# A change to a kernel

A Trainium2 kernel in Tile. Each change is traced through the code before it is run; then its result is given, and at the end why.

## The inputs

From the reference program:

~~~python
D_MODEL = 1024
BATCH = 1
SEQ = 512
DEPTH = 2
CHUNK = 64
HEAD_DIM = 64
SWA_HEADS = 8
SWA_KV_HEADS = 2
SWA_GROUP = SWA_HEADS // SWA_KV_HEADS
SWA_WINDOW = 128
SWA_WIN_CHUNKS = (SWA_WINDOW + CHUNK - 1) // CHUNK
RWKV_HEADS = 4
RWKV_W_RANK = 64
RWKV_A_RANK = 64
RWKV_G_RANK = 128
RWKV_GN_EPS = 64e-5
FOX_HEADS = 4
FOX_BLOCK = 128
DSA_HEADS = 4
IDX_HEADS = 4
IDX_DIM = 64
DSA_TOPK_MAX = 256
DSA_BLOCK = 128
D_FF = 2816
N_EXPERTS = 8
TOP_K = 2
D_FF_EXPERT = 1408
N_DENSE = (DEPTH + 1) // 2
N_MOE = DEPTH // 2
N_BRANCHES = 4
DN_ALPHA = (2 * DEPTH) ** 0.25
DN_BETA = (8 * DEPTH) ** -0.25
LN_EPS = 1e-5
ATTN_SCALE = HEAD_DIM ** -0.5
IDX_SCALE = IDX_DIM ** -0.5
IDX_W_SCALE = IDX_HEADS ** -0.5
SWA_Q = SWA_HEADS * HEAD_DIM
SWA_KV = SWA_KV_HEADS * HEAD_DIM
RWKV_W = RWKV_HEADS * HEAD_DIM
FOX_W = FOX_HEADS * HEAD_DIM
DSA_W = DSA_HEADS * HEAD_DIM
MIX_WIDTHS = (SWA_Q, RWKV_W, FOX_W, DSA_W)
MIX_WIDTH = SWA_Q + RWKV_W + FOX_W + DSA_W
D_IN = sum(IN_GROUPS)
~~~

The reference program's inputs, by name, type and shape:

~~~text
x: float32 [1, 512, 1024]
w_in: float32 [2, 1024, 7368]
swa_sinks: float32 [2, 8]
rwkv_mu: float32 [2, 1024]
rwkv_w0: float32 [2, 256]
rwkv_w_up: float32 [2, 64, 256]
rwkv_a0: float32 [2, 256]
rwkv_a_up: float32 [2, 64, 256]
rwkv_g_up: float32 [2, 128, 256]
rwkv_k_k: float32 [2, 256]
rwkv_k_a: float32 [2, 256]
rwkv_r_k: float32 [2, 4, 64]
rwkv_gn_g: float32 [2, 256]
rwkv_gn_b: float32 [2, 256]
fox_f_bias: float32 [2, 4]
gate_bias: float32 [2, 4, 1024]
w_branch: float32 [2, 1280, 1024]
w_out: float32 [2, 1024, 1024]
ln_g: float32 [2, 2, 1024]
ln_b: float32 [2, 2, 1024]
ffn_w1: float32 [1, 1024, 2816]
ffn_w3: float32 [1, 1024, 2816]
ffn_w2: float32 [1, 2816, 1024]
router_w: float32 [1, 1024, 8]
router_b: float32 [1, 8]
exp_w1: float32 [1, 8, 1024, 1408]
exp_w3: float32 [1, 8, 1024, 1408]
exp_w2: float32 [1, 8, 1408, 1024]
~~~

## The kernel

This version passes the check below. Parts that the changes do not touch are left out, as marked.

~~~python
import math
from contextlib import ExitStack
import numpy as np
import concourse.bass as bass
import concourse.tile as tile
from concourse import mybir
F32 = mybir.dt.float32
F32R = mybir.dt.float32r
BF16 = mybir.dt.bfloat16
I32 = mybir.dt.int32
AF = mybir.ActivationFunctionType
OP = mybir.AluOpType
AX = mybir.AxisListType
PSUM = bass.MemoryType.PSUM
P = 128
T = 512
D = 1024
KB = D // P
TB = T // P
FF = 2816
FB = FF // P
NE = 8
FE = 1408
EB = FE // P
C = 64
NCH = T // C
ALPHA = math.sqrt(2.0)
NEG = -1.0e30
REPL = -3.4e38
INADM = -3.0e38
SWA0, RWKV0, FOX0, DSA0, GATE0 = 0, 768, 1792, 2564, 3272
TAGS = dict(rw=26, qk=10, o=12, pt=7, v=4, x=8, lc=4)
WBUFS = (2, 3)
MBUFS = dict(wraw=4, whi=3, wlo=3)
NS = 160
NR = 3
HOT = 1000000
PTAGS = dict(mm=3, s=1, t=1, o=1, r=1, y=1)
VC_SWA, VC_FOX, VC_F, VC_DSA, VC_WI = 0, 128, 384, 388, 452
NVC = 456
# ... lines 41 to 47 stand in the diff
        self.pp = ctx.enter_context(tc.tile_pool(name="pp", bufs=2, space=PSUM))
        with tc.tile_pool(name="tmpc", bufs=1) as tp:
            self.consts(tp)
        self.scope = ctx.enter_context(ExitStack())
        self.vec = self.scope.enter_context(tc.tile_pool(name="vec", bufs=1))
        self.sp = self.scope.enter_context(tc.tile_pool(name="sp", bufs=2))
        self.rf = self.scope.enter_context(tc.tile_pool(name="rf", bufs=1))
    def tap(self, name, ap):
        if name in self.taps:
            self.nc.sync.dma_start(self.taps[name], ap)
    def ps(self, tag):
        return self.pp.tile([P, 512], F32, name="ps_" + tag, tag=tag, bufs=PTAGS[tag])
    def bt(self, tag, dt=F32):
        return self.rf.tile([P, T], dt, name="bt_" + tag, tag=tag, bufs=TAGS[tag])
    def raw(self):
        return self.wp.tile([P, 1024], F32, name="wraw", tag="wraw", bufs=WBUFS[0])
    def split(self, src, n, tag="w"):
        nc = self.nc
        hi = self.wp.tile([P, 1024], F32R, name="whi", tag="whi", bufs=WBUFS[1])
        lo = self.wp.tile([P, 1024], F32R, name="wlo", tag="wlo", bufs=WBUFS[1])
        shp = src.shape
        h, l = hi[:, :n], lo[:, :n]
# ... lines 70 to 72 left out
        with self.tc.high_priority():
            nc.scalar.copy(h, src)
            nc.vector.tensor_sub(l, src, h.bitcast(F32))
        return h, l
    def load_w(self, src, k, n):
        raw = self.raw()[:, :k * n].rearrange("p (k c) -> p k c", k=k)
        with self.tc.high_priority():
            self.nc.sync.dma_start(raw, src.rearrange("(k p) c -> p k c", p=P))
        return self.split(raw, k * n)
    def mm3(self, ps, wh, wl, xh, xl, start, stop):
        mm = self.nc.tensor.matmul
        mm(ps, wh, xh, start=start, stop=False)
        mm(ps, wh, xl, start=False, stop=False)
        mm(ps, wl, xh, start=False, stop=stop)
    def consts(self, tp):
# ... lines 88 to 90 left out
        nc.gpsimd.affine_select(self.ident, self.ident, pattern=[[1, P]], base=0, channel_multiplier=-1,
# ... lines 92 to 100 left out
        nc.gpsimd.affine_select(self.m_causal, self.m_causal, pattern=[[-1, P]], base=0, channel_multiplier=1,
                                compare_op=OP.is_ge, fill=NEG)
        self.tri = cp.tile([P, P], F32, name="tri")
        nc.vector.memset(self.tri, 1.0)
        nc.gpsimd.affine_select(self.tri, self.tri, pattern=[[1, P]], base=0, channel_multiplier=-1,
                                compare_op=OP.is_ge, fill=0.0)
# ... lines 107 to 112 left out
        for half in range(2):
# ... lines 114 to 123 left out
        for par in range(2):
            for r in range(2):
                s = self.m_rw[64 * r:64 * r + 64, par, :]
                ac = 0 if par == 0 else 1
                for cb in range(2):
                    strict = cb == ac
                    sub = s[:, 64 * cb:64 * cb + 64]
                    nc.gpsimd.affine_select(sub, sub, pattern=[[1, 64]], base=-1 if strict else 0,
                                            channel_multiplier=-1, compare_op=OP.is_ge, fill=0.0)
# ... lines 133 to 144 left out
        nc.gpsimd.iota(ii, pattern=[[0, 1]], base=0, channel_multiplier=1)
        nc.gpsimd.iota(jj, pattern=[[1, 64]], base=0, channel_multiplier=0)
# ... lines 147 to 159 left out
        for l in range(6):
            nc.vector.tensor_scalar(t, jqf[:, 0, l], -1.0, 1.0, op0=OP.mult, op1=OP.add)
            nc.vector.tensor_scalar(t, t, iqf[:, 0, l:l + 1], None, op0=OP.mult)
            nc.vector.scalar_tensor_tensor(self.lev[:, l], jqf[:, 1, l], iqf[:, 1, l:l + 1], t,
                                           op0=OP.is_equal, op1=OP.mult)
        self.lev0t = cp.tile([P, 64], F32, name="lev0t")
        nc.vector.tensor_scalar(t, iqf[:, 0, 0:1].to_broadcast([P, 64]), -1.0, 1.0, op0=OP.mult, op1=OP.add)
        nc.vector.tensor_mul(t, t, jqf[:, 0, 0])
        nc.vector.scalar_tensor_tensor(self.lev0t, jqf[:, 1, 0], iqf[:, 1, 0:1], t, op0=OP.is_equal, op1=OP.mult)
# ... lines 169 to 173 left out
    def load_x(self, src):
        self.x = []
        for tb in range(TB):
            xt = [self.bt(self.xtag), self.bt(self.xtag)]
            for h in range(2):
                self.nc.sync.dma_start(xt[h], src[tb * P:(tb + 1) * P, h * 512:(h + 1) * 512])
            self.x.append(xt)
    def store_x(self, tb, dst):
        for h in range(2):
            self.nc.sync.dma_start(dst[tb * P:(tb + 1) * P, h * 512:(h + 1) * 512], self.x[tb][h])
    def new_xt(self):
        self.xh = self.xp.tile([P, KB, T], F32R, name="xh", tag="xh")
        self.xl = self.xp.tile([P, KB, T], F32R, name="xl", tag="xl")
    def transpose_x(self, tb, tags=("mm", "s")):
        nc = self.nc
        ts = slice(tb * P, (tb + 1) * P)
        for hf in range(2):
            pt = self.ps(tags[hf])
            for j in range(4):
                nc.tensor.transpose(pt[:, j * P:(j + 1) * P], self.x[tb][hf][:, j * P:(j + 1) * P], self.ident)
            p3 = pt.rearrange("p (a b) -> p a b", a=4)
            h = self.xh[:, hf * 4:hf * 4 + 4, ts]
            nc.scalar.copy(h, p3)
            nc.vector.tensor_sub(self.xl[:, hf * 4:hf * 4 + 4, ts], p3, h.bitcast(F32))
    def ln_consts(self, layer, which):
        nc = self.nc
        out = []
        for n in ("ln_g", "ln_b"):
            t = [self.bt(self.ctag), self.bt(self.ctag)]
            for h in range(2):
                nc.sync.dma_start(t[h], self.I[n][layer, which:which + 1, h * 512:(h + 1) * 512].to_broadcast([P, 512]))
            out.append(t)
        return out
    def stats(self, tb, half):
# ... lines 208 to 214 stand in the diff
        nc.vector.bn_aggr(mv, self.st[tb].rearrange("p a b -> p (a b)"))
# ... lines 216 to 221 stand in the diff
            nc.vector.scalar_tensor_tensor(x[h], x[h], rs, b[h], op0=OP.mult, op1=OP.add)
    def load_vecs(self, layer):
        nc, I = self.nc, self.I
        rows = self.bt("pt")[0:64, 0:P]
        self.vo = {}
        r = 0
        nc.vector.memset(rows, 0.0)
        for name, src in (("mu", I["rwkv_mu"][layer]), ("w0", I["rwkv_w0"][layer]), ("a0", I["rwkv_a0"][layer]),
                          ("k_k", I["rwkv_k_k"][layer]), ("k_a", I["rwkv_k_a"][layer]),
                          ("r_k", I["rwkv_r_k"][layer].rearrange("h d -> (h d)")),
                          ("gb", I["gate_bias"][layer].rearrange("i d -> (i d)"))):
            n = src.shape[0] // P
            nc.sync.dma_start(rows[r:r + n, :], src.rearrange("(n p) -> n p", p=P))
            self.vo[name] = r
            r += n
        pt = self.ps("r")
        nc.tensor.transpose(pt[:, 0:64], rows, self.ident[0:64, 0:64])
        self.V = self.vec.tile([P, 64], F32, name="V", tag="V")
        nc.vector.tensor_copy(self.V, pt[:, 0:64])
# ... lines 241 to 243 left out
        nc.vector.tensor_scalar(self.V1[:, m:m + 8], self.V[:, m:m + 8], -1.0, 1.0, op0=OP.mult, op1=OP.add)
        self.nsink = self.vec.tile([P, 8], F32, name="nsink", tag="nsink")
        nc.sync.dma_start(self.nsink, I["swa_sinks"][layer:layer + 1, :].to_broadcast([P, 8]))
        nc.vector.tensor_scalar(self.nsink, self.nsink, -1.0, None, op0=OP.mult)
        self.fb = self.vec.tile([P, 4], F32, name="fb", tag="fb")
        nc.sync.dma_start(self.fb, I["fox_f_bias"][layer:layer + 1, :].to_broadcast([P, 4]))
        self.gn = self.vec.tile([P, 2, 256], F32, name="gn", tag="gn")
        nc.sync.dma_start(self.gn[:, 0], I["rwkv_gn_g"][layer:layer + 1, :].to_broadcast([P, 256]))
        nc.sync.dma_start(self.gn[:, 1], I["rwkv_gn_b"][layer:layer + 1, :].to_broadcast([P, 256]))
        self.wa_up = self.vec.tile([P, 256], F32, name="wa_up", tag="wa_up")
        nc.sync.dma_start(self.wa_up[0:64], I["rwkv_w_up"][layer])
        nc.sync.dma_start(self.wa_up[64:128], I["rwkv_a_up"][layer])
        self.g_up = self.vec.tile([P, 256], F32, name="g_up", tag="g_up")
        nc.sync.dma_start(self.g_up, I["rwkv_g_up"][layer])
    def vcol(self, name, g, half=False):
        t = self.V1 if half else self.V
        return t[:, self.vo[name] + g:self.vo[name] + g + 1]
    def load_cols(self, layer, pieces):
        raw = self.raw().rearrange("p (k c) -> p k c", k=KB)
        o = 0
        with self.tc.high_priority():
# ... lines 265 to 271 left out
        ps = self.ps("mm")
# ... lines 273 to 310 left out
    def v_proj(self, layer):
        nc, I = self.nc, self.I
        accs = [self.ps(t) for t in ("s", "t", "o", "mm")]
        w = I["w_in"][layer]
        for q in range(4):
            raw = self.raw()[:, :2 * NVC].rearrange("p (k c) -> p k c", k=2)
# ... lines 317 to 322 left out
            for kk in range(2):
                k = q * 2 + kk
                for tb in range(TB):
                    ts = slice(tb * P, (tb + 1) * P)
# ... lines 327 to 332 left out
        for tb in range(TB):
# ... lines 334 to 337 left out
    def attend(self, s3, nh, nk, nsink=None):
# ... lines 339 to 341 left out
        nm = mx[:, 2:2 + nh]
# ... lines 343 to 360 left out
        pt = self.ps("t")
# ... lines 362 to 370 left out
    def quad(self, b, nk, logits, kblocks, vcol, o, nsink=None):
# ... lines 372 to 391 left out
        ts = slice(b * P, (b + 1) * P)
        for g in range(2):
            self.put_o(o[g], ts, ot[:, g * P:(g + 1) * P])
    def new_o(self, key, tag="o"):
        self.o[key] = self.bt(tag, F32R), self.bt(tag, F32R)
        return self.o[key]
    def put_o(self, o, ts, ps):
        hi, lo = o
# ... lines 400 to 421 left out
        for tb in range(TB):
# ... lines 423 to 429 left out
        for off in (0, 32):
            nc.vector.tensor_sub(lf[:, :, off:off + 4], z[:, 0], z[:, 1])
        cps = self.ps("s")
        for tb in range(TB):
# ... lines 434 to 440 left out
        nc.scalar.activation(cx, cps, AF.Copy, scale=-8.0)
# ... lines 442 to 507 left out
    def rwkv_prep(self, g, r, k, wa, th, bonus):
# ... lines 509 to 517 left out
        for tb in range(TB):
# ... lines 519 to 526 left out
        for tb in range(TB):
# ... lines 528 to 531 left out
        ps = self.ps("r")
        nc.tensor.matmul(ps, self.wa_up[0:64, gs], th[0:64], start=True, stop=True)
        lw = self.bt("rw")
        nc.scalar.activation(lw, ps, AF.Tanh, scale=0.5, bias=self.vcol("w0", g, True))
        nc.vector.tensor_scalar(lw, lw, -0.5 * c, -0.5 * c, op0=OP.mult, op1=OP.add)
        ps = self.ps("r")
        nc.tensor.matmul(ps, self.wa_up[64:128, gs], wa[64:128], start=True, stop=True)
        a = self.bt("rw")
        nc.scalar.activation(a, ps, AF.Tanh, scale=0.5, bias=self.vcol("a0", g, True))
        nc.vector.tensor_scalar(a, a, 0.5, 0.5, op0=OP.mult, op1=OP.add)
        L, e_cur = self.bt("rw"), self.bt("rw")
        for tb in range(TB):
            ts = slice(tb * P, (tb + 1) * P)
# ... lines 545 to 549 left out
        nc.scalar.activation(e_neg, L, AF.Exp, scale=-1.0)
# ... lines 551 to 557 left out
        for q in range(2):
            for par in range(2):
                rows = slice(64 * par, 64 * par + 64)
                s0, s1 = (0, 1) if par == 0 else (1, 0)
                cs = slice(4 * q, 4 * q + 4)
# ... lines 563 to 566 left out
        for tb in range(TB):
# ... lines 568 to 571 left out
    def rwkv(self, layer, pr):
# ... lines 573 to 583 left out
        nc.scalar.activation(gl, gl, AF.Tanh, scale=0.5)
# ... lines 585 to 593 left out
        for tb in range(TB):
            ts = slice(tb * P, (tb + 1) * P)
# ... lines 596 to 600 left out
            for half in range(2):
                src = slice(64 * half, 64 * half + 64)
# ... lines 603 to 613 left out
        for c0 in (0, 4):
# ... lines 615 to 701 left out
            for tb in (c0 // 2, c0 // 2 + 1):
                yps = self.ps("y")
                for half in range(2):
                    ch = 2 * tb + half
                    yr = slice(64 * half, 64 * half + 64)
# ... lines 707 to 717 left out
                    for g in range(2):
                        for par in range(2):
                            rows = slice(64 * par, 64 * par + 64)
                            h = 2 * g + par
                            rs = ARt[g][ch // 4][:, ch % 4, 1 - par]
# ... lines 723 to 744 left out
                ts = slice(tb * P, (tb + 1) * P)
# ... lines 746 to 748 left out
                st = bp.tile([P, 4, 6], F32, name="gst", tag="gst", bufs=2)
                mv = bp.tile([P, 4, 2], F32, name="gmv", tag="gmv", bufs=2)
# ... lines 751 to 753 left out
                rs = bp.tile([P, 4], F32, name="grs", tag="grs", bufs=2)
# ... lines 755 to 776 left out
        ps = self.proj_b(layer, (GATE0 + i * D + c * P, P))
# ... lines 778 to 781 left out
    def merge(self, layer):
        tc, nc, I = self.tc, self.nc, self.I
# ... lines 784 to 792 left out
        for n, (name, i, nkb, r0) in enumerate(order):
            wb = I["w_branch"][layer, r0:r0 + nkb * P, :]
            oh = [self.o[(name, k)][0] for k in range(nkb)]
# ... lines 796 to 803 left out
                ps = self.ps("mm")
# ... lines 805 to 818 left out
        if layer == 1:
            self.scope.close()
            self.xtag, self.ctag = "x", "lc"
            self.sp = self.rf = self.ctx.enter_context(tc.tile_pool(name="mp", bufs=1))
        self.proj_a(lambda k0, nk, c0: I["w_out"][layer, k0 * P:(k0 + nk) * P, c0:c0 + 512], KB,
                    lambda k, ts: (mh[k][:, ts], ml[k][:, ts]), layer, 0)
    def proj_a(self, wsrc, nk, lhs, layer, which):
# ... lines 826 to 829 left out
        def mm(acc, k, tb, h, l):
            ah, al = lhs(k, slice(tb * P, (tb + 1) * P))
            nc.tensor.matmul(acc, ah, h, start=k == 0, stop=False)
            nc.tensor.matmul(acc, ah, l, start=False, stop=False)
            nc.tensor.matmul(acc, al, h, start=False, stop=k == nk - 1)
        def take(tb, half, acc):
            xs = self.x[tb][half]
            nc.vector.scalar_tensor_tensor(xs, xs, ALPHA, acc, op0=OP.mult, op1=OP.add)
            self.stats(tb, half)
        for half in range(2):
# ... lines 840 to 864 left out
    def hot(self):
        return self.tc.high_priority(HOT)
# ... lines 867 to 871 left out
    def after(self, layer, which, tb):
        self.store_x(tb, self.xs[layer * 2 + which])
# ... lines 874 to 877 left out
        if f"x{layer}{which}_{tb}" in self.taps:
            for h in range(2):
                self.nc.sync.dma_start(self.taps[f"x{layer}{which}_{tb}"][:, h * 512:h * 512 + 512], self.x[tb][h])
    def hidden(self, w1, w3, nf):
        nc = self.nc
        gh, gl = [], []
        for f in range(nf):
                pss = []
                for w in (w1, w3):
                    h, l = self.load_w(w[:, f * P:(f + 1) * P], KB, P)
                    ps = self.ps("mm")
                    for k in range(KB):
                        self.mm3(ps, h[:, k], l[:, k], self.xh[:, k], self.xl[:, k], k == 0, k == KB - 1)
                    pss.append(ps)
                s = self.bt("pt")
                nc.scalar.activation(s, pss[0], AF.Silu)
                nc.vector.tensor_mul(s, s, pss[1])
                a, b = [self.bt("rw" if i < 26 else "qk" if i < 36 else "o", F32R) for i in (2 * f, 2 * f + 1)]
                nc.scalar.copy(a, s)
                nc.vector.tensor_sub(b, s, a.bitcast(F32))
                gh.append(a)
                gl.append(b)
        return gh, gl
    def ffn(self):
        I = self.I
        gh, gl = self.hidden(I["ffn_w1"][0], I["ffn_w3"][0], FB)
        self.proj_a(lambda k0, nk, c0: I["ffn_w2"][0, k0 * P:(k0 + nk) * P, c0:c0 + 512], FB,
                    lambda k, ts: (gh[k][:, ts], gl[k][:, ts]), 0, 1)
    def moe_raw(self):
        i = self.nraw = getattr(self, "nraw", -1) + 1
        return self.alt("wraw", i, WBUFS[0], F32)
    def alt(self, tag, i, nb, dt):
        n = nb + MBUFS[tag]
        if i % n < nb:
            return self.wp.tile([P, 1024], dt, name=tag, tag=tag, bufs=nb)
        return self.rf.tile([P, 1024], dt, name="m" + tag, tag="m" + tag, bufs=MBUFS[tag])
    def moe_split(self, src):
        nc = self.nc
        i = self.nsp = getattr(self, "nsp", -1) + 1
        hi = self.alt("whi", i, WBUFS[1], F32R)
        lo = self.alt("wlo", i, WBUFS[1], F32R)
        n = src.shape[-1]
        with self.tc.high_priority():
            nc.scalar.copy(hi[:, :n], src)
            nc.vector.tensor_sub(lo[:, :n], src, hi[:, :n].bitcast(F32))
        return hi, lo
    def route_begin(self):
        nc, I, mp = self.nc, self.I, self.rf
        self.rw = mp.tile([P, KB, NE], F32, name="rwt")
        nc.sync.dma_start(self.rw, I["router_w"][0].rearrange("(k p) e -> p k e", p=P))
        self.rb = mp.tile([P, NE], F32, name="rb")
        nc.sync.dma_start(self.rb, I["router_b"][0:1, :].to_broadcast([P, NE]))
        it = lambda name, shape, pat, base, cm: (mp.tile([P] + shape, F32, name=name), pat, base, cm)
        self.num = {}
        for name, n, pat, base, cm in (("e", NE, [[1, NE]], 0, 0), ("s", NS, [[1, NS]], 0, 0),
                                       ("t", TB, [[P, TB]], 0, 1)):
            t = mp.tile([P, n], F32, name="num_" + name)
            nc.gpsimd.iota(t, pattern=pat, base=base, channel_multiplier=cm, allow_small_or_imprecise_dtypes=True)
            self.num[name] = t
        new = lambda name, shape: mp.tile([P] + shape, F32, name=name)
        self.tris = mp.tile([P, P], BF16, name="tris")
        nc.vector.memset(self.tris, 1.0)
        nc.gpsimd.affine_select(self.tris, self.tris, pattern=[[1, P]], base=-1, channel_multiplier=-1,
                                compare_op=OP.is_ge, fill=0.0)
        self.ones2 = mp.tile([P, P], BF16, name="ones2")
# ... lines 943 to 949 stand in the diff
                       allow_small_or_imprecise_dtypes=True)
        self.top = new("top", [TB, 8])
        self.idx = mp.tile([P, TB, 8], mybir.dt.uint32, name="idx")
        self.idf = new("idf", [TB, 2])
        self.oh = new("oh", [2, TB, NE])
        self.M = mp.tile([P, TB, NE], BF16, name="M")
        self.cum = new("cum", [TB, NE])
        self.rank = new("rank", [TB, NE])
    def route_tb(self, tb):
        nc, mp = self.nc, self.rf
        xT = mp.tile([P, KB, P], F32, name="xT", tag="xg", bufs=2)
        for hf in range(2):
            pt = self.ps("mm")
            for j in range(4):
                nc.tensor.transpose(pt[:, j * P:(j + 1) * P], self.x[tb][hf][:, j * P:(j + 1) * P], self.ident)
            p3 = pt.rearrange("p (a b) -> p a b", a=4)
            (nc.vector.tensor_copy if hf else nc.scalar.copy)(xT[:, hf * 4:hf * 4 + 4], p3)
        ps = self.ps("r")
        for k in range(KB):
            nc.tensor.matmul(ps[:, 0:NE], xT[:, k], self.rw[:, k], start=k == 0, stop=k == KB - 1)
        lg = mp.tile([P, NE], F32, name="lg", tag="lg", bufs=2)
        nc.vector.tensor_add(lg, ps[:, 0:NE], self.rb)
        nc.vector.max(self.top[:, tb], lg)
        nc.vector.max_index(self.idx[:, tb], self.top[:, tb], lg)
        nc.vector.tensor_copy(self.idf[:, tb], self.idx[:, tb, 0:2])
        for j in range(2):
            nc.vector.tensor_scalar(self.oh[:, j, tb], self.num["e"], self.idf[:, tb, j:j + 1], None, op0=OP.is_equal)
        nc.vector.tensor_add(self.M[:, tb], self.oh[:, 0, tb], self.oh[:, 1, tb])
        ps = self.ps("y")
        for b in range(tb + 1):
            nc.tensor.matmul(ps[:, 0:NE], self.tris if b == tb else self.ones2, self.M[:, b], start=b == 0, stop=b == tb)
        nc.vector.tensor_copy(self.cum[:, tb], ps[:, 0:NE])
        nc.vector.scalar_tensor_tensor(self.rank[:, tb], ps[:, 0:NE], 1.0, self.M[:, tb], op0=OP.add, op1=OP.mult)
    def dispatch(self):
        nc, mp = self.nc, self.rf
# ... lines 985 to 991 stand in the diff
        for e in range(NE):
            oh = mp.tile([P, TB, NS], BF16, name="ohs", tag="ohs", bufs=3)
            for tb in range(TB):
                nc.vector.tensor_scalar(oh[:, tb], self.sb, self.rank[:, tb, e:e + 1], None, op0=OP.is_equal)
            for tb in range(TB):
                nc.tensor.matmul(p2[:, e], oh[:, tb, 0:P], self.pb[:, tb], start=tb == 0, stop=tb == TB - 1,
                                 skip_group_check=True)
            r = 32 * (e % 4)
            for tb in range(TB):
                nc.tensor.matmul(p2[r:r + 32, 8 + e // 4], oh[:, tb, P:NS], self.pb[:, tb], start=tb == 0,
                                 stop=tb == TB - 1, skip_group_check=True)
            if e == 0:
                number(0, 1)
                self.tokens(0)
            if e == 3:
                number(1, 4)
                number(8, 9)
                self.more_tokens(0)
# ... lines 1010 to 1015 stand in the diff
                                          in_offset=bass.IndirectOffsetOnAxis(ap=col, axis=0))
        return t
    def tokens(self, e):
        nc = self.nc
        g = self.gather(self.xsrc, self.tok[:, e:e + 1], "xg")
        self.turn_rows(g, e % 2)
    def turn_rows(self, g, i):
        nc = self.nc
        for hf in range(2):
            pt = self.ps("ry"[hf])
            for j in range(4):
                nc.tensor.transpose(pt[:, j * P:(j + 1) * P], g[:, (hf * 4 + j) * P:(hf * 4 + j + 1) * P], self.ident)
            p3 = pt.rearrange("p (a b) -> p a b", a=4)
            h = self.xe[:, i, 0, hf * 4:hf * 4 + 4]
            nc.scalar.copy(h, p3)
            nc.vector.tensor_sub(self.xe[:, i, 1, hf * 4:hf * 4 + 4], p3, h.bitcast(F32))
    def more_tokens(self, q):
        nc = self.nc
        g = self.gather(self.xsrc, self.tok[:, 8 + q:9 + q], "xo")
        self.xo = self.rf.tile([P, KB, P], F32, name="xo", tag="xo", bufs=1)
        for hf in range(2):
            pt = self.ps("ry"[hf])
            for j in range(4):
                nc.tensor.transpose(pt[:, j * P:(j + 1) * P], g[:, (hf * 4 + j) * P:(hf * 4 + j + 1) * P], self.ident)
            p3 = pt.rearrange("p (a b) -> p a b", a=4)
            (nc.vector.tensor_copy if hf else nc.scalar.copy)(self.xo[:, hf * 4:hf * 4 + 4], p3)
    def triple(self):
        i = self.ntr = getattr(self, "ntr", -1) + 1
        return [self.ps(t) for t in (("mm", "mm", "mm") if i % 2 == 0 else ("s", "t", "o"))]
    def mm3x(self, ps, ah, al, wh, wl, start, stop):
        mm = self.nc.tensor.matmul
# ... lines 1047 to 1068 stand in the diff
                    mm(ps[:, :n], xh[:, k], a, start=k == 0, stop=False)
                    mm(ps[:, :n], xh[:, k], b, start=False, stop=False)
                    mm(ps[:, :n], xl[:, k], a, start=False, stop=k == KB - 1)
                raws.append(r3)
            for i in range(2):
                for j in range(2):
                    q = 32 * (2 * i + j)
                    mm(po[q:q + 32, :n], self.xo[:, k0 + i, r:r + 32], raws[j][:, i], start=k0 == 0,
                       stop=k0 == KB - 2, skip_group_check=True)
        g = self.rf.tile([P, 512], F32, name="g", tag="g", bufs=3)
        with self.tc.high_priority():
            nc.scalar.activation(g[:, :n], pa[:, :n], AF.Silu)
            nc.vector.tensor_mul(g[:, :n], g[:, :n], pb[:, :n])
            go = self.rf.tile([P, 512], F32, name="go", tag="go", bufs=2)
            nc.scalar.copy(go[:, :n], po[:, :n])
        return g, go, c, n
    def turn_main(self, g, c, n, gt):
        nc = self.nc
        nb = n // P
        pt = self.ps("r")
        for j in range(nb):
            nc.tensor.transpose(pt[:, j * P:(j + 1) * P], g[:, j * P:(j + 1) * P], self.ident)
        p3 = pt[:, :n].rearrange("p (a b) -> p a b", a=nb)
        h = gt[:, 0, c * 4:c * 4 + nb]
        with self.tc.high_priority():
            nc.scalar.copy(h, p3)
            nc.vector.tensor_sub(gt[:, 1, c * 4:c * 4 + nb], p3, h.bitcast(F32))
    def turn(self, st):
        nc = self.nc
        g, go, c, n = st
        nb = n // P
        gt, gto = self.gT
        self.turn_main(g, c, n, gt)
        pt = self.ps("y")
        for j in range(nb):
            nc.tensor.matmul(pt[:, j * 64:(j + 1) * 64], go[:, j * P:(j + 1) * P], self.ident64, start=True, stop=True)
        p3 = pt[:, :nb * 64].rearrange("p (a b) -> p a b", a=nb)
        o = gto[:, c * 4:c * 4 + nb]
        with self.tc.high_priority():
            nc.scalar.activation(o, p3[:, :, 0:32], AF.Silu)
            nc.vector.tensor_mul(o, o, p3[:, :, 32:64])
    def new_gT(self):
        self.gT = (self.rf.tile([P, 2, EB, P], F32R, name="gt", tag="gt", bufs=2),
                   self.rf.tile([P, EB, 32], F32, name="gto", tag="gto", bufs=2))
    def down(self, e, gT):
        nc, I = self.nc, self.I
        mm = nc.tensor.matmul
        gt, gto = gT
        p0, p1, po = self.triple()
        for f0 in range(0, EB, 2):
            fs = range(f0, min(EB, f0 + 2))
            raws = []
            for f in fs:
                raw = self.moe_raw()
                with self.tc.high_priority():
                    nc.sync.dma_start(raw, I["exp_w2"][0, e, f * P:(f + 1) * P, :])
                h, l = self.moe_split(raw)
                for hf, ps in enumerate((p0, p1)):
                    a, b = h[:, hf * 512:(hf + 1) * 512], l[:, hf * 512:(hf + 1) * 512]
                    mm(ps, gt[:, 0, f], a, start=f == 0, stop=False)
                    mm(ps, gt[:, 0, f], b, start=False, stop=False)
                    mm(ps, gt[:, 1, f], a, start=False, stop=f == EB - 1)
                raws.append(raw)
            for f, raw in zip(fs, raws):
                for hf in range(2):
# ... lines 1134 to 1139 stand in the diff
            nc.scalar.copy(y[:, 0:512], p0)
            nc.vector.tensor_copy(y[:, 512:], p1)
            nc.gpsimd.dma_start(self.Y[e * P:(e + 1) * P, :], y)
            nc.scalar.copy(yo, po)
        return yo
    def down_more(self, e, yo):
        nc = self.nc
        ps = self.ps("y")
# ... lines 1148 to 1154 stand in the diff
        tc, nc, I, mp = self.tc, self.nc, self.I, self.rf
        mm = nc.tensor.matmul
        new = lambda name, shape, dt=F32: mp.tile([P] + shape, dt, name=name)
        nt = NE * NR
        ps = self.ps("r")
        for b in range(TB):
            mm(ps[:, 0:NE], self.ones2, self.M[:, b], start=b == 0, stop=b == TB - 1)
        cnt = new("cnt", [NE])
        nc.vector.tensor_copy(cnt, ps[:, 0:NE])
        mx = new("cmax", [1])
        nc.vector.tensor_reduce(mx, cnt, op=OP.max, axis=AX.X)
        mxi = new("cmaxi", [1], I32)
        nc.vector.tensor_copy(mxi, mx)
        most = nc.values_load(mxi[0:1, 0:1], min_val=0, max_val=T)
        with tc.If(most > NS):
            num = mp.tile([P, T], F32, name="num_f", tag="g", bufs=3)
            nc.gpsimd.iota(num, pattern=[[1, T]], base=0, channel_multiplier=0, allow_small_or_imprecise_dtypes=True)
            need = new("need", [NE, NR])
            for j in range(NR):
                nc.vector.tensor_scalar(need[:, :, j], cnt, float(-NS - P * j), None, op0=OP.add)
            nc.vector.tensor_scalar(need, need, 0.0, None, op0=OP.max)
            needi = new("needi", [NE, NR], I32)
            nc.vector.tensor_copy(needi, need)
            d_need = dp.tile([1, nt], I32, name="d_need")
            nc.sync.dma_start(d_need, needi[0:1].rearrange("p e j -> p (e j)"))
            tk = self.ps("y")
            for e in range(NE):
                for j in range(NR):
                    oh = mp.tile([P, TB, P], F32, name="ohr", tag="go", bufs=2)
                    nc.vector.scalar_tensor_tensor(oh[:, :, 0:P], num[:, None, 0:P].to_broadcast([P, TB, P]),
                                                   float(1 + NS + P * j),
                                                   self.rank[:, :, e:e + 1].to_broadcast([P, TB, P]), op0=OP.add,
                                                   op1=OP.is_equal)
                    q = e * NR + j
                    for b in range(TB):
                        mm(tk[:, q:q + 1], oh[:, b, 0:P], self.num["t"][:, b:b + 1], start=b == 0, stop=False,
                           skip_group_check=True)
                        mm(tk[:, q:q + 1], oh[:, b, 0:P], self.ones, start=False, stop=b == TB - 1,
                           skip_group_check=True)
            tf = new("tf", [nt])
            nc.vector.tensor_scalar(tf, tk[:, 0:nt], -1.0, None, op0=OP.add)
            t0 = new("t0", [nt])
            nc.vector.tensor_scalar(t0, tf, 0.0, None, op0=OP.max)
# ... lines 1198 to 1219 left out
    def rest_tile(self, e, q, d_tf, d_ti, d_cw, num):
        tc, nc, I, mp = self.tc, self.nc, self.I, self.rf
        mm = nc.tensor.matmul
        new = lambda name, shape, dt=F32: mp.tile([P] + shape, dt, name=name)
        tf, ti, cw = new("q_tf", [1]), new("q_ti", [1], I32), new("q_cw", [TB])
# ... lines 1225 to 1227 left out
        self.turn_rows(self.gather(self.xsrc, ti, "xg"), 0)
        xh, xl = self.xe[:, 0, 0], self.xe[:, 0, 1]
        gt = mp.tile([P, 2, EB, P], F32R, name="gt", tag="gt", bufs=2)
        for c in range(3):
            n = min(512, FE - c * 512)
            cs = slice(c * 512, c * 512 + n)
            pa, pb, _ = self.triple()
            for w, ps in ((I["exp_w1"], pa), (I["exp_w3"], pb)):
                for k0 in range(0, KB, 2):
                    raw = self.moe_raw()[:, :2 * n]
                    for i in range(2):
                        k = k0 + i
                        nc.sync.dma_start(raw[:, i * n:(i + 1) * n],
                                          w[0, bass.ds(e, 1), k * P:(k + 1) * P, cs].rearrange("o p c -> p (o c)"))
                    h, l = self.moe_split(raw)
                    for i in range(2):
                        k = k0 + i
                        a, b = h[:, i * n:(i + 1) * n], l[:, i * n:(i + 1) * n]
                        self.mm3x(ps[:, :n], xh[:, k], xl[:, k], a, b, k == 0, k == KB - 1)
            g = mp.tile([P, 512], F32, name="g", tag="g", bufs=3)
            nc.scalar.activation(g[:, :n], pa[:, :n], AF.Silu)
            nc.vector.tensor_mul(g[:, :n], g[:, :n], pb[:, :n])
            self.turn_main(g, c, n, gt)
        p0, p1, _ = self.triple()
        for f in range(EB):
            raw = self.moe_raw()
            nc.sync.dma_start(raw, I["exp_w2"][0, bass.ds(e, 1), f * P:(f + 1) * P, :].rearrange("o p c -> p (o c)"))
            h, l = self.moe_split(raw)
            for hf, ps in enumerate((p0, p1)):
                hs = slice(hf * 512, (hf + 1) * 512)
                self.mm3x(ps, gt[:, 0, f], gt[:, 1, f], h[:, hs], l[:, hs], f == 0, f == EB - 1)
        y = mp.tile([P, D], F32, name="yr", tag="yr", bufs=2)
        nc.scalar.copy(y[:, 0:512], p0)
        nc.vector.tensor_copy(y[:, 512:], p1)
        oh = mp.tile([P, T], F32, name="go", tag="go", bufs=2)
        nc.vector.tensor_scalar(oh, num, tf, None, op0=OP.is_equal)
        for b in range(TB):
            for hf in range(2):
                ps = self.ps("ry"[hf])
                mm(ps, oh[:, b * P:(b + 1) * P], y[:, hf * 512:(hf + 1) * 512], start=True, stop=True)
                xs = self.x[b][hf]
                nc.vector.scalar_tensor_tensor(xs, ps, cw[:, b:b + 1], xs, op0=OP.mult, op1=OP.add)
    def slots(self):
# ... lines 1271 to 1290 stand in the diff
        wt = self.wt = new("wt", [TB, 2])
        top = self.top
        nc.vector.tensor_sub(wt[:, :, 1], top[:, :, 1], top[:, :, 0])
        nc.scalar.activation(wt[:, :, 1], wt[:, :, 1], AF.Exp)
        nc.vector.tensor_scalar(wt[:, :, 0], wt[:, :, 1], 1.0, None, op0=OP.add)
        nc.vector.reciprocal(wt[:, :, 0], wt[:, :, 0])
# ... lines 1297 to 1302 stand in the diff
        with self.hot():
            self.dispatch()
# ... lines 1305 to 1313 stand in the diff
            if e + 1 < NE:
                self.tokens(e + 1)
            for c in (1, 2):
                st = self.up(e, c)
                if c == 1:
                    if e > 0:
                        self.down_more(e - 1, yo)
                    self.turn(st)
            last = st
            if e == 3:
# ... lines 1324 to 1354 stand in the diff
        for tb in range(TB):
            n.transpose_x(tb)
        n.mixer(0)
        if stage < 2:
            return
        n.ffn()
        if stage < 3:
            return
        n.mixer(1)
        n.moe(dp)
_INS = ["x", "w_in", "swa_sinks", "rwkv_mu", "rwkv_w0", "rwkv_w_up", "rwkv_a0", "rwkv_a_up", "rwkv_g_up", "rwkv_k_k",
        "rwkv_k_a", "rwkv_r_k", "rwkv_gn_g", "rwkv_gn_b", "fox_f_bias", "gate_bias", "w_branch", "w_out", "ln_g",
        "ln_b", "ffn_w1", "ffn_w3", "ffn_w2", "router_w", "router_b", "exp_w1", "exp_w3", "exp_w2"]
def kernel(**inputs):
    import concourse.bacc as bacc
    from concourse.bass_utils import run_bass_kernel_spmd
    nc = bacc.Bacc("TRN2", target_bir_lowering=False, num_devices=1)
# ... lines 1372 to 1376 left out
    out = nc.dram_tensor("out_0_dram", (1, T, D), F32, kind="ExternalOutput").ap()
# ... lines 1378 to 1381 left out
~~~

## The check

Each version is built for the chip and then run in the instruction-level simulator with its race detector on. The run must end, and the outputs must be finite and agree with the reference within bounds. A version can fail by a data race, a semaphore race, a deadlock, NaN or inf, wrong values, a read of memory that it has not written, or a refusal by the build. The simulator fills memory that was never written with NaN and refuses most reads of bytes that still belong to an earlier tile. Tile gives a tile its slot at its first write; tiles of one tag take their slots in the order in which the code first writes them, while other ready work may be reordered; a deadlock over slots is found when the kernel is built.

## Change 1, to the kernel above

~~~diff
--- before.py
+++ after.py
@@ -41,7 +41,7 @@
 class Net:
     def __init__(self, tc, I, out, ctx, taps=None):
         self.tc, self.nc, self.I, self.out, self.taps = tc, tc.nc, I, out, taps or {}
-        self.ctx, self.xtag, self.ctag, self.st = ctx, "pt", "v", {}
+        self.ctx, self.xtag, self.ctag, self.st, self.pre = ctx, "pt", "v", {}, {}
         self.const = ctx.enter_context(tc.tile_pool(name="const", bufs=1))
         self.xp = ctx.enter_context(tc.tile_pool(name="xp", bufs=1))
         self.wp = ctx.enter_context(tc.tile_pool(name="wp", bufs=2))
@@ -208,7 +208,7 @@
         if half == 0:
             self.st[tb] = self.sp.tile([P, 2, 6], F32, name="bst", tag="bst", bufs=4)
         self.nc.vector.bn_stats(self.st[tb][:, half], self.x[tb][half])
-    def layer_norm(self, tb, g, b):
+    def layer_norm(self, tb, g, b, spread=False):
         nc = self.nc
         x = self.x[tb]
         mv = self.sp.tile([P, 2], F32, name="mv", tag="mv", bufs=2)
@@ -216,6 +216,14 @@
         rs = self.sp.tile([P, 1], F32, name="rs", tag="rs", bufs=2)
         nc.vector.tensor_scalar(rs, mv[:, 1:2], 1e-5, None, op0=OP.add)
         nc.gpsimd.tensor_tensor(rs, rs, self.mhalf[:, 0:1], op=OP.pow)
+        if spread:
+            nm = self.sp.tile([P, 1], F32, name="nm", tag="nm", bufs=2)
+            nc.vector.scalar_tensor_tensor(nm, mv[:, 0:1], -1.0, rs, op0=OP.mult, op1=OP.mult)
+            for h in range(2):
+                nc.scalar.activation(x[h], x[h], AF.Identity, scale=rs, bias=nm)
+                nc.vector.tensor_mul(x[h], x[h], g[h])
+                nc.gpsimd.tensor_add(x[h], x[h], b[h])
+            return
         for h in range(2):
             nc.vector.scalar_tensor_tensor(x[h], x[h], mv[:, 0:1], g[h], op0=OP.subtract, op1=OP.mult)
         for h in range(2):
@@ -943,7 +951,8 @@
         nc.vector.memset(self.ones2, 1.0)
         self.sb = mp.tile([P, NS], BF16, name="num_sb")
         nc.vector.tensor_scalar(self.sb, self.num["s"], 1.0, None, op0=OP.add)
-        self.pb = mp.tile([P, TB, 2], BF16, name="num_pb")
+        self.pb = mp.tile([P, TB, 3], BF16, name="num_pb")
+        nc.vector.memset(self.pb[:, :, 2], 1.0)
         nc.gpsimd.iota(self.pb[:, :, 0], pattern=[[0, TB]], base=0, channel_multiplier=1,
                        allow_small_or_imprecise_dtypes=True)
         nc.gpsimd.iota(self.pb[:, :, 1], pattern=[[1, TB]], base=0, channel_multiplier=0,
@@ -985,7 +994,8 @@
         ps = self.ps("o")
         self.tok = mp.tile([P, 10], I32, name="tok")
         tf = mp.tile([P, 10], F32, name="tok_f")
-        p2 = ps[:, 0:20].rearrange("p (e j) -> p e j", j=2)
+        self.own = mp.tile([P, 10], F32, name="own")
+        p2 = ps[:, 0:30].rearrange("p (e j) -> p e j", j=3)
         def number(a, b):
             nc.vector.tensor_scalar(tf[:, a:b], p2[:, a:b, 1], float(P), None, op0=OP.mult)
             nc.vector.tensor_add(self.tok[:, a:b], tf[:, a:b], p2[:, a:b, 0])
@@ -1010,6 +1020,8 @@
             if e == 7:
                 number(4, 8)
                 number(9, 10)
+        nc.vector.tensor_scalar(tf, p2[:, :, 2], -1.0, None, op0=OP.add)
+        nc.vector.tensor_add(self.own, tf, self.tok)
     def gather(self, src, col, name):
         t = self.rf.tile([P, D], F32, name=name, tag="xg", bufs=2)
         self.nc.gpsimd.indirect_dma_start(out=t, out_offset=None, in_=src,
@@ -1047,22 +1059,33 @@
         mm(ps, ah, wh, start=start, stop=False)
         mm(ps, ah, wl, start=False, stop=False)
         mm(ps, al, wh, start=False, stop=stop)
+    def load_up(self, e, c, k0, j):
+        key = (e, c, k0, j)
+        if key not in self.pre:
+            n = min(512, FE - c * 512)
+            raw = self.moe_raw()[:, :2 * n]
+            w = self.I[("exp_w1", "exp_w3")[j]][0, e, k0 * P:(k0 + 2) * P, c * 512:c * 512 + n]
+            with self.tc.high_priority():
+                self.nc.sync.dma_start(raw.rearrange("p (k c) -> p k c", k=2), w.rearrange("(k p) c -> p k c", p=P))
+            return raw, None
+        return self.pre.pop(key)
+    def preload(self, n):
+        for i, (k0, j) in enumerate([(k0, j) for k0 in range(0, KB, 2) for j in range(2)][:n]):
+            raw, _ = self.load_up(0, 0, k0, j)
+            self.pre[(0, 0, k0, j)] = raw, self.moe_split(raw) if i < 4 else None
     def up(self, e, c):
         nc, I = self.nc, self.I
         mm = nc.tensor.matmul
         n = min(512, FE - c * 512)
-        cs = slice(c * 512, c * 512 + n)
         pa, pb, po = self.triple()
         r = 32 * (e % 4)
         xh, xl = self.xe[:, e % 2, 0], self.xe[:, e % 2, 1]
         for k0 in range(0, KB, 2):
             raws = []
-            for j, (w, ps) in enumerate(((I["exp_w1"], pa), (I["exp_w3"], pb))):
-                raw = self.moe_raw()[:, :2 * n]
+            for j, ps in enumerate((pa, pb)):
+                raw, hl = self.load_up(e, c, k0, j)
                 r3 = raw.rearrange("p (k c) -> p k c", k=2)
-                with self.tc.high_priority():
-                    nc.sync.dma_start(r3, w[0, e, k0 * P:(k0 + 2) * P, cs].rearrange("(k p) c -> p k c", p=P))
-                h, l = self.moe_split(raw)
+                h, l = hl or self.moe_split(raw)
                 for i in range(2):
                     k = k0 + i
                     a, b = h[:, i * n:(i + 1) * n], l[:, i * n:(i + 1) * n]
@@ -1134,6 +1157,8 @@
                     q = 32 * (2 * (f % 2) + hf)
                     mm(po[q:q + 32], gto[:, f], raw[:, hf * 512:(hf + 1) * 512], start=f < 2, stop=f >= EB - 2,
                        skip_group_check=True)
+        if e == NE - 1:
+            return p0, p1, po
         y = self.rf.tile([P, D], F32, name="yr", tag="yr", bufs=2)
         yo = self.rf.tile([P, 512], F32, name="yo", tag="yo", bufs=1)
         with self.tc.high_priority():
@@ -1148,7 +1173,7 @@
         nc.tensor.matmul(ps[0:64], self.ident64, yo, start=True, stop=True)
         ys = self.rf.tile([64, 512], F32, name="ys", tag="ys", bufs=2)
         nc.vector.tensor_copy(ys, ps[0:64])
-        r = NE * P + 32 * e
+        r = (NE - 1) * P + 32 * e
         for hf in range(2):
             nc.gpsimd.dma_start(self.Y[r:r + 32, hf * 512:(hf + 1) * 512], ys[32 * hf:32 * hf + 32])
     def rest(self, dp):
@@ -1271,20 +1296,23 @@
         nc, mp = self.nc, self.rf
         new = lambda name, shape: mp.tile([P] + shape, F32, name=name)
         off = new("off", [NE])
-        nc.vector.tensor_scalar(off, self.num["e"], 32.0 - P, float(NE * P - P), op0=OP.mult, op1=OP.add)
+        nc.vector.tensor_scalar(off, self.num["e"], 32.0 - P, float((NE - 2) * P), op0=OP.mult, op1=OP.add)
         s = new("slot", [TB, NE])
         t = new("slot_t", [TB, NE])
+        keep = new("keep", [TB, NE])
         bc = lambda a: a[:, None].to_broadcast([P, TB, NE])
+        nc.vector.tensor_scalar(keep, self.cum, float(NS), None, op0=OP.is_lt)
+        nc.vector.memset(keep[:, :, NE - 1:NE], 0.0)
         nc.vector.scalar_tensor_tensor(s, bc(self.num["e"]), float(P), self.cum, op0=OP.mult, op1=OP.add)
         nc.vector.scalar_tensor_tensor(t, self.cum, float(P), bc(off), op0=OP.is_ge, op1=OP.mult)
         nc.vector.tensor_add(s, s, t)
-        nc.vector.scalar_tensor_tensor(s, self.cum, float(NS), s, op0=OP.is_lt, op1=OP.mult)
+        nc.vector.tensor_mul(s, s, keep)
         sf = new("slot_f", [2, TB])
         kp = new("slot_k", [2, TB])
         for j in range(2):
             nc.vector.tensor_mul(t, self.oh[:, j], s)
             nc.vector.tensor_reduce(sf[:, j], t, op=OP.add, axis=AX.X)
-            nc.vector.scalar_tensor_tensor(t, self.cum, float(NS), self.oh[:, j], op0=OP.is_lt, op1=OP.mult)
+            nc.vector.tensor_mul(t, self.oh[:, j], keep)
             nc.vector.tensor_reduce(kp[:, j], t, op=OP.add, axis=AX.X)
         self.slot = mp.tile([P, 2, TB], I32, name="slot_i")
         nc.vector.tensor_copy(self.slot, sf)
@@ -1297,6 +1325,59 @@
         nc.vector.tensor_mul(wt[:, :, 1], wt[:, :, 1], wt[:, :, 0])
         self.wk = new("wk", [TB, 2])
         nc.vector.tensor_mul(self.wk, wt, kp.rearrange("p j t -> p t j"))
+        self.wl = new("wl", [TB])
+        t2 = new("wl2", [TB])
+        nc.vector.tensor_mul(self.wl, self.oh[:, 0, :, NE - 1], wt[:, :, 0])
+        nc.vector.tensor_mul(t2, self.oh[:, 1, :, NE - 1], wt[:, :, 1])
+        nc.vector.tensor_add(self.wl, self.wl, t2)
+    def take_rows(self):
+        nc = self.nc
+        for tb in range(TB):
+            for j in range(2):
+                t = self.gather(self.Y, self.slot[:, j, tb:tb + 1], "yg")
+                for half in range(2):
+                    xs = self.x[tb][half]
+                    nc.vector.scalar_tensor_tensor(xs, t[:, half * 512:(half + 1) * 512], self.wk[:, tb, j:j + 1], xs,
+                                                   op0=OP.mult, op1=OP.add)
+    def last_begin(self):
+        nc, mp = self.nc, self.rf
+        num = mp.tile([P, T], F32, name="num_t", tag="go", bufs=2)
+        nc.gpsimd.iota(num, pattern=[[1, T]], base=0, channel_multiplier=0, allow_small_or_imprecise_dtypes=True)
+        ido = mp.tile([P, 2], F32, name="ido")
+        nc.vector.memset(ido, -1.0)
+        for h in range(2):
+            for i in range(2):
+                r = 32 * (2 * i + h)
+                nc.vector.tensor_copy(ido[r:r + 32, h:h + 1], self.own[96:128, 9:10])
+        self.ohl = []
+        for n, col in enumerate((self.own[:, NE - 1:NE], ido[:, 0:1], ido[:, 1:2])):
+            t = mp.tile([P, T], F32R, name="ohl", tag="g", bufs=3)
+            nc.vector.tensor_scalar(t, num, col, None, op0=OP.is_equal)
+            self.ohl.append(t)
+    def last(self, pss, g, b):
+        nc, mp = self.nc, self.rf
+        mm = nc.tensor.matmul
+        hl = []
+        for n, ps in enumerate(pss):
+            t = mp.tile([P, 2, 512], F32R, name="yl", tag="xg" if n == 2 else "yr", bufs=2)
+            nc.scalar.copy(t[:, 0], ps)
+            nc.vector.tensor_sub(t[:, 1], ps, t[:, 0].bitcast(F32))
+            hl.append(t)
+        tags = ("r", "y", "s", "t", "o", "mm", "mm", "mm")
+        for tb in range(TB):
+            ts = slice(tb * P, (tb + 1) * P)
+            for half in range(2):
+                ps = self.ps(tags[tb * 2 + half])
+                a, o = self.ohl[0][:, ts], self.ohl[1 + half][:, ts]
+                mm(ps, a, hl[half][:, 0], start=True, stop=False)
+                mm(ps, a, hl[half][:, 1], start=False, stop=False)
+                mm(ps, o, hl[2][:, 0], start=False, stop=False)
+                mm(ps, o, hl[2][:, 1], start=False, stop=True)
+                xs = self.x[tb][half]
+                nc.vector.scalar_tensor_tensor(xs, ps, self.wl[:, tb:tb + 1], xs, op0=OP.mult, op1=OP.add)
+                self.stats(tb, half)
+            self.layer_norm(tb, g, b, spread=True)
+            self.store_x(tb, self.out)
     def moe(self, dp):
         nc, I, mp = self.nc, self.I, self.rf
         self.xe = self.xp.tile([P, 2, 2, KB, P], F32R, name="xe", tag="xh")
@@ -1305,9 +1386,11 @@
         for tb in range(TB):
             for half in range(2):
                 nc.scalar.mul(self.x[tb][half], self.x[tb][half], ALPHA)
+        self.slots()
+        self.preload(6)
+        self.rest(dp)
         self.new_gT()
         st = self.up(0, 0)
-        self.slots()
         for e in range(NE):
             gT = self.gT
             self.turn(st)
@@ -1324,31 +1407,22 @@
                 self.more_tokens(1)
             if e + 1 < NE:
                 st = self.up(e + 1, 0)
+            else:
+                self.take_rows()
+                g, b = self.ln_consts(1, 1)
             self.turn(last)
+            if e == NE - 1:
+                self.last_begin()
             yo = self.down(e, gT)
-            self.new_gT()
-        self.down_more(NE - 1, yo)
-        self.rest(dp)
-        g, b = self.ln_consts(1, 1)
-        for tb in range(TB):
-            for j in range(2):
-                t = self.moe_raw()
-                nc.gpsimd.indirect_dma_start(out=t, out_offset=None, in_=self.Y,
-                                             in_offset=bass.IndirectOffsetOnAxis(ap=self.slot[:, j, tb:tb + 1], axis=0))
-                for half in range(2):
-                    xs = self.x[tb][half]
-                    nc.vector.scalar_tensor_tensor(xs, t[:, half * 512:(half + 1) * 512], self.wk[:, tb, j:j + 1], xs,
-                                                   op0=OP.mult, op1=OP.add)
-                    if j:
-                        self.stats(tb, half)
-            self.layer_norm(tb, g, b)
-            self.store_x(tb, self.out)
+            if e + 1 < NE:
+                self.new_gT()
+        self.last(yo, g, b)
 def build(tc, I, out, taps=None, stage=99):
     with ExitStack() as ctx:
         n = Net(tc, I, out, ctx, taps)
         dp = ctx.enter_context(tc.tile_pool(name="dp", bufs=1, space=bass.MemoryType.DRAM))
         n.xs = [dp.tile([T, D], F32, name=f"xs{i}") for i in range(3)]
-        n.Y = dp.tile([NE * NS, D], F32, name="Y")
+        n.Y = dp.tile([(NE - 1) * NS, D], F32, name="Y")
         n.xsrc = I["x"][0]
         n.load_x(n.xsrc)
         n.new_xt()
~~~

### Trace

1. The hunks in order.
 - `Net.__init__`: adds the dict `self.pre`.
 - `layer_norm`: adds a `spread` path with tile `nm` (tag `nm`, 2 bufs), work on ScalarE, VectorE and GpSimd.
 - `route_begin`: `pb` grows to `[P, 4, 3]` BF16, third column set to 1.
 - `dispatch`: PSUM tag `o` is used over columns 0:30 instead of 0:20; new `own` `[P, 10]`.
 - `load_up`, `preload`, `up`: weight loads go through `self.pre`; tags `wraw`/`mwraw`, `whi`/`mwhi`, `wlo`/`mwlo`.
 - `down`: the last expert returns its PSUM triple.
 - `down_more`, `slots`, `build`: `Y` shrinks to 7*160 = 1120 rows, with new `keep` and `wl`.
 - `take_rows`, `last_begin`, `last`: new final combine; tags `xg`, `yr`, `g`, `go` and all PSUM tags.
 - `moe`: order becomes `slots`, `preload(6)`, `rest(dp)`, `new_gT`, `up(0, 0)`; `take_rows` and `last` replace the tail.

2. `layer_norm(spread=True)`. `nm` = mean * -1 * rs, and the activation gives x*rs + nm = (x - mean)*rs, then times g and plus b. `rs` and `nm` are both written before the activation. ScalarE takes `[P,1]` scale and bias pointers, and the GpSimd add touches SBUF only. This is the same function as before, so it closes.

3. `pb` and `own`. Expert e writes columns 3e..3e+2; overflow writes columns 24..26 (e < 4) or 27..29 on the quadrant `r = 32 * (e % 4)`. Does a `start=True` spoil a neighbour's sum? Each group runs its four matmuls consecutively on TensorE and is finished before the next start. The Trainium skill (PSUM — Partial Sum Buffer) states that `first_mm` clears bits, not data, so finished columns keep their values. After e = 7 all ten triples are written on all four quadrants. A filled slot gives count 1, `own` = token; an empty one gives 0 - 1 + 0 = -1, which matches no token in `num`. This closes by arithmetic.

4. Y indices. `off` at e is 768 - 96e. For e = 6, cum = 130: 768 + 130 + 192 = 1090, and `down_more(6)` writes from 896 + 192 = 1088, row 2 of that block: 1090. For e = 0, cum = 128: 128 + 768 = 896, the start of its block. The highest row is 1119 of 1120. Expert 7 has `keep` 0, giving row 0 with weight 0. The indices close.

5. `preload(6)`. The list starts (0,0), (0,1), (2,0), (2,1), (4,0), (4,1). Each `load_up` calls `moe_raw`, whose `alt` uses n = `WBUFS[0]` + `MBUFS["wraw"]` = 2 + 4 = 6. Calls 0 and 1 take both `wraw` slots of `wp`; calls 2 to 5 take all four `mwraw` slots of `rf`. The DMA in `load_up` is the first write, so all six slots are taken. Indices 0..3 are also split, taking hi/lo calls 0..3: three slots of `whi`, one of `mwhi`, and likewise for lo.

6. When are those six raws freed? `up(0, 0)` pops each and still reads them: `mm(po[q:q + 32, :n], self.xo[:, k0 + i, r:r + 32], raws[j][:, i], ...)`. Raws 4 and 5 are also read there by `hl or self.moe_split(raw)`. So no raw slot is released before instructions of `up(0, 0)`.

7. Does anything ask for a raw slot between `preload(6)` and `up(0, 0)`? `self.rest(dp)` stands between. Its body is under `with tc.If(most > NS)`, and `rest_tile` runs `raw = self.moe_raw()[:, :2 * n]` followed by `nc.sync.dma_start(raw[:, i * n:(i + 1) * n], ...)`. The lines that call `rest_tile`, 1198 to 1219, are left out; its signature and the `bass.ds(e, 1)` reads show it as the body of that overflow path, and no other visible caller exists. The next raw call is number 6, 6 % 6 = 0: tag `wraw` in `wp`. Both slots of that tag belong to preloaded raws 0 and 1. Call 8 would meet `mwraw`, also fully held.

8. Could the scheduler escape by running `up(0, 0)` before the conditional? First, the instructions inside an If are scheduled as one unit that outside instructions cannot be interleaved with, so `up(0, 0)` cannot slip in between the conditional's entry and its first raw load. Second, `rest_tile` runs `self.turn_rows(self.gather(self.xsrc, ti, "xg"), 0)`, which writes `self.xe[:, 0, 0]` and `self.xe[:, 0, 1]`. `up(0, 0)` reads `self.xe[:, e % 2, 0]` with e = 0, the same bytes, and is later in code. Its matmuls must follow those writes. Both also take PSUM through `triple`, with rest first.

9. The cycle is therefore: `rest_tile`'s first weight DMA needs a `wraw` slot; that slot's release needs `up(0, 0)`'s matmuls on raw 0; those matmuls need the `xe` writes inside the conditional, and the conditional as a unit needs the weight DMA. The runtime value of `most` does not help, because slots are assigned while the branch is being built. In the code before the change `rest` stood after every `up` and `down`, when no raw had a pending reader.

10. A second consequence of the move: `dispatch` calls `self.tokens(0)`, filling `xe[:, 0]` with expert 0's tokens. `rest_tile` would overwrite them before `up(0, 0)`, so a taken branch would also give wrong expert 0 values. An untaken one would not. This ranks below the cycle, as it depends on counts above 160.

11. hi/lo tags in `rest_tile`: the next split calls are 4 and 5, both free `mwhi` slots, then call 6 wants `whi`, held by preloaded splits 0..2 until `up(0, 0)`. The same cycle exists there even if raw slots were free.

12. The tail. `ntr` for the last `down` is index 31 if rest's calls are even in number per trace (four per `rest_tile`), so it holds `s`, `t`, `o`. `last` first copies all three out, then uses `r`, `y`, `s`, `t`, `o`, `mm` x3. Three `ohl` tiles fit tag `g` with 3 bufs, since no later `up` needs it. `ido` for expert 7 reads `self.own[96:128, 9:10]`, matching `r` = 96, and places it at quadrants 2i + h, which matches `q = 32 * (2 * (f % 2) + hf)` in `down`. `yl` tiles are 4 KiB per partition like the other tiles of `xg` and `yr`. No fault is found here.

13. Weighing: indices, PSUM use and the final combine hold. The slot cycle between `preload(6)`, the raw loads of `rest` and `up(0, 0)` is independent of data and is met while building. The overwritten `xe[:, 0]` would only matter later. The one reservation is the unseen calling code in lines 1198 to 1219. The forecast is a deadlock over slots found by the build.

Verdict before the run: it deadlocks (chance of passing: 6 in 100).

### Result

The version deadlocked.

~~~text
DeadlockException: Deadlock detected!
Tile wraw_14045 (needed by I-13697, BassTileConditionalBlock from kernel.py::1194) is waiting for a slot of tag 'wraw' (without tag= or offset=, a tile's tag is its name) of pool 'wp' (bufs=2); all of that tag's slots are held by wraw_13644, wraw_13650.
If the tiles on a line above must be live at the same time, raise bufs= for their tag or give some of them another tag.
  line 1452, in kernel: with tile.TileContext(nc) as tc:
~~~

## Trying a fix

Steps 7, 9 and 11 found it: `wraw_14045` is the conditional's weight tile, and `wraw_13644` and `wraw_13650` are preloaded raws 0 and 1. The overflow path must ask only for slots `preload(6)` leaves free; step 10's `xe[:, 0]` overwrite needs the same separation.

~~~diff
--- before.py
+++ after.py
@@ -920,9 +920,15 @@
             return self.wp.tile([P, 1024], dt, name=tag, tag=tag, bufs=nb)
         return self.rf.tile([P, 1024], dt, name="m" + tag, tag="m" + tag, bufs=MBUFS[tag])
-    def moe_split(self, src):
-        nc = self.nc
-        i = self.nsp = getattr(self, "nsp", -1) + 1
-        hi = self.alt("whi", i, WBUFS[1], F32R)
-        lo = self.alt("wlo", i, WBUFS[1], F32R)
+    def rest_raw(self):
+        return self.rf.tile([P, 1024], F32, name="qraw", tag="xg", bufs=2)
+    def moe_split(self, src, rest=False):
+        nc = self.nc
+        if rest:
+            hi = self.rf.tile([P, 1024], F32R, name="mwhi", tag="mwhi", bufs=MBUFS["whi"])
+            lo = self.rf.tile([P, 1024], F32R, name="mwlo", tag="mwlo", bufs=MBUFS["wlo"])
+        else:
+            i = self.nsp = getattr(self, "nsp", -1) + 1
+            hi = self.alt("whi", i, WBUFS[1], F32R)
+            lo = self.alt("wlo", i, WBUFS[1], F32R)
         n = src.shape[-1]
         with self.tc.high_priority():
@@ -1251,6 +1257,6 @@
         nc.sync.dma_start(ti, d_ti[bass.ds(q, 1), :].rearrange("o p -> p o"))
         nc.sync.dma_start(cw, d_cw[bass.ds(e, 1)].rearrange("o p b -> p (o b)"))
-        self.turn_rows(self.gather(self.xsrc, ti, "xg"), 0)
-        xh, xl = self.xe[:, 0, 0], self.xe[:, 0, 1]
+        self.turn_rows(self.gather(self.xsrc, ti, "xg"), 1)
+        xh, xl = self.xe[:, 1, 0], self.xe[:, 1, 1]
         gt = mp.tile([P, 2, EB, P], F32R, name="gt", tag="gt", bufs=2)
         for c in range(3):
@@ -1260,10 +1266,10 @@
             for w, ps in ((I["exp_w1"], pa), (I["exp_w3"], pb)):
                 for k0 in range(0, KB, 2):
-                    raw = self.moe_raw()[:, :2 * n]
+                    raw = self.rest_raw()[:, :2 * n]
                     for i in range(2):
                         k = k0 + i
                         nc.sync.dma_start(raw[:, i * n:(i + 1) * n],
                                           w[0, bass.ds(e, 1), k * P:(k + 1) * P, cs].rearrange("o p c -> p (o c)"))
-                    h, l = self.moe_split(raw)
+                    h, l = self.moe_split(raw, True)
                     for i in range(2):
                         k = k0 + i
@@ -1276,7 +1282,7 @@
         p0, p1, _ = self.triple()
         for f in range(EB):
-            raw = self.moe_raw()
+            raw = self.rest_raw()
             nc.sync.dma_start(raw, I["exp_w2"][0, bass.ds(e, 1), f * P:(f + 1) * P, :].rearrange("o p c -> p (o c)"))
-            h, l = self.moe_split(raw)
+            h, l = self.moe_split(raw, True)
             for hf, ps in enumerate((p0, p1)):
                 hs = slice(hf * 512, (hf + 1) * 512)
~~~

The overflow path takes raws from the two `xg` slots, free after `dispatch`, and splits from the two slots left in each of `mwhi` and `mwlo`. It uses `xe[:, 1]`, which `tokens(1)` fills only later, so expert 0 stays intact. No tag gains a buffer. The main risks are the left-out lines 1198 to 1219, which may hold `xg`, and a fault in the new tail that the deadlock hid. Chance of passing: 74 in 100.

The patched version deadlocked.

~~~text
DeadlockException: Deadlock detected!
Tile mwraw_14685 (needed by I-14686, InstDMACopy from kernel.py::1075) is waiting for a slot of tag 'mwraw' (without tag= or offset=, a tile's tag is its name) of pool 'mp' (bufs=4); all of that tag's slots are held by mwraw_13656, mwraw_13662, mwraw_13668, mwraw_13670.
Tile wraw_14617 (needed by I-14618, InstDMACopy from kernel.py::1075) is waiting for a slot of tag 'wraw' (without tag= or offset=, a tile's tag is its name) of pool 'wp' (bufs=2); all of that tag's slots are held by wraw_13644, wraw_13650.
Tile mwhi_14048 (needed by I-13697, BassTileConditionalBlock from kernel.py::1200) is waiting for a slot of tag 'mwhi' (without tag= or offset=, a tile's tag is its name) of pool 'mp' (bufs=3); only 1 of that tag's slots is held (by mwhi_13664), but this control-flow block can't start until as many are free as its body uses.
[cut]
~~~

### A second try, on top of the first

The first try's cause holds, but its patch fell short. The conditional no longer waits on `wraw`; `mwhi_14048` now stops it. `preload(6)` splits four raws, so call 3 holds `mwhi_13664`, leaving two of three slots. The message asks for as many free as the body uses; `rest_tile` takes `mwhi` at each of its many splits, hence all three. The waits on `wraw_14617` and `mwraw_14685` at line 1075 follow: later loads need raws still held for `up(0, 0)`, which stands behind the conditional. `mwlo` has the same arithmetic; the message is cut there. The path needs tags with no preload in them. Tag `yr` has two slots of the same size, one for hi and one for lo, and is otherwise first used by `y` afterwards.

~~~diff
--- before.py
+++ after.py
@@ -925,6 +925,6 @@
         nc = self.nc
         if rest:
-            hi = self.rf.tile([P, 1024], F32R, name="mwhi", tag="mwhi", bufs=MBUFS["whi"])
-            lo = self.rf.tile([P, 1024], F32R, name="mwlo", tag="mwlo", bufs=MBUFS["wlo"])
+            hi = self.rf.tile([P, 1024], F32R, name="qhi", tag="yr", bufs=2)
+            lo = self.rf.tile([P, 1024], F32R, name="qlo", tag="yr", bufs=2)
         else:
             i = self.nsp = getattr(self, "nsp", -1) + 1
~~~

At the conditional both `yr` slots are free, since the first `down` stands later in the code, and inside it each hi and lo pair is released by its matmuls before the next pair or `y`. Both `xg` slots are free too. No preload shares a tag with the printed path, and no space is added. Left are the cut message, lines 1198 to 1219, and the tail that no run has reached yet. Chance of passing: 77 in 100.

The patched version passed the check.

The run confirms the patched build and values in the simulator; it was not run on a chip. It cures the fault and keeps `preload(6)` ahead of `rest`. The overflow path gives up rotation over more buffers: it has two raw slots, and one pair for hi and lo. Placing `self.preload(6)` after `self.rest(dp)` was another place; it was not run. The move to `xe[:, 1]` was not tested alone, and no run shows the branch taken.

## Why change 1 failed

Two rules decide. Tile schedules an `If` as one unit that outside instructions cannot be interleaved with, so no outside matmul can free a slot once the block has started. The second message adds that the block starts only when as many slots of that tag, `mwhi`, are free as its body uses. A few free buffers in a tag that the body rotates through are therefore not enough.

The `xe` reads were not the whole tie: with `xe[:, 1]` in the conditional the build still deadlocked. The printed code leaves another: `up(0, 0)` takes its PSUM tiles by `triple` after `rest` in code order, and tiles of one tag are first written in that order.

Before the change `rest` stood after the last `down`, when no expert weight tile had a reader still to come.

On a chip. The build stops while the instructions are being ordered, so no program exists and nothing reaches a chip.

The trace in hindsight. The verdict was right. Steps 5 to 7 and 9 decided it, and the first message confirms the pool, the tag and the two holders. Step 7 rested on the left-out caller of `rest_tile`; the first message settles that the conditional asks for `wraw`.

Step 11 calls two `mwhi` slots free and looks for trouble only at call 6. The second run shows that free slots for the next requests do not suffice: the block waits at its start for all that its body uses of a tag.

Step 12 has a wrong number: `rest` now runs before every `up`, and each traced `rest_tile` makes four `triple` calls, so the last `down` is call 31 plus a multiple of four. That index is still odd, so `s`, `t`, `o` holds.

Step 10's overwrite of `xe[:, 0]` is real in the code when the branch is taken. The patched version moves the printed write to `xe[:, 1]`, which `tokens(1)` fills later.

To carry over. When prefetched tiles are held across a Tile `If`, count the slots of every tag that the conditional body uses, even if the branch would not be taken at run time. As many slots of a tag must be free when the block starts as its body takes for new tiles of that tag, so none of those may be held by a tile whose last reader has to wait for the block.
